# A change to a kernel

A Trainium2 kernel in raw Bass. Each change is traced through the code before it is run; then its result is given, and at the end why.

## The inputs

From the reference program:

~~~python
D_MODEL = 1024
BATCH = 1
SEQ = 1024
DEPTH = 1
DEC_BATCH = 8
DEC_SEQ = 16
PAST_LEN = 128
CHUNK = 64
MIX_WIDTH = D_MODEL
RMS_EPS = 1e-6
R_HEAD_DIM = 64
R_WIDTH = MIX_WIDTH // 2
R_HEADS = R_WIDTH // R_HEAD_DIM
R_DECAY_LORA = 64
R_AAA_LORA = 64
R_GATE_LORA = 160
P_RWKV = 3 * R_WIDTH + R_DECAY_LORA + R_AAA_LORA + R_GATE_LORA
R_SPLITS = (R_WIDTH, 2 * R_WIDTH, 3 * R_WIDTH, 3 * R_WIDTH + R_DECAY_LORA,
            3 * R_WIDTH + R_DECAY_LORA + R_AAA_LORA)
LN_X_EPS = 64e-5
L2_EPS = 1e-12
A_HEAD_DIM = 64
A_WIDTH = MIX_WIDTH - R_WIDTH
A_HEADS = A_WIDTH // A_HEAD_DIM
A_KV_HEADS = 2
A_GROUP = A_HEADS // A_KV_HEADS
A_KV_WIDTH = A_KV_HEADS * A_HEAD_DIM
A_SCALE = A_HEAD_DIM ** -0.5
WINDOW = 128
W_CHUNKS = WINDOW // CHUNK
BAND = (W_CHUNKS + 1) * CHUNK
P_TOTAL = P_RWKV + A_WIDTH + 2 * A_KV_WIDTH
PEER_HEADS = 8
PEER_QDIM = 256
PEER_HALF = PEER_QDIM // 2
N_KEYS = 128
N_EXPERTS = N_KEYS * N_KEYS
PEER_TOPK = 16
PEER_BLOCK = 256
~~~

The reference program's inputs, by name, type and shape:

~~~text
x_prompt: float32 [1, 1024, 1024]
x_sample: float32 [8, 16, 1024]
state_rwkv_shift: float32 [1, 8, 1, 1824]
state_rwkv_wkv: float32 [1, 8, 8, 64, 64]
cache_swa_k: float32 [1, 8, 128, 2, 64]
cache_swa_v: float32 [1, 8, 128, 2, 64]
norm_mix_g: float32 [1, 1024]
w_in: float32 [1, 1024, 2592]
rwkv_mu: float32 [1, 1824]
rwkv_w0: float32 [1, 512]
rwkv_w2: float32 [1, 64, 512]
rwkv_a0: float32 [1, 512]
rwkv_a2: float32 [1, 64, 512]
rwkv_g2: float32 [1, 160, 512]
rwkv_k_k: float32 [1, 512]
rwkv_k_a: float32 [1, 512]
rwkv_r_k: float32 [1, 8, 64]
rwkv_ln_w: float32 [1, 512]
rwkv_ln_b: float32 [1, 512]
attn_sinks: float32 [1, 8]
attn_out_g: float32 [1, 512]
w_out: float32 [1, 1024, 1024]
norm_ffn_g: float32 [1, 1024]
peer_w_q: float32 [1, 1024, 2048]
peer_key1: float32 [1, 128, 128]
peer_key2: float32 [1, 128, 128]
peer_down: float32 [1, 16384, 1024]
peer_up: float32 [1, 16384, 1024]
norm_final_g: float32 [1024]
~~~

## The kernel

This version passes the check below. Parts that the changes do not touch are left out, as marked.

~~~python
import math
from contextlib import ExitStack
import numpy as np
import concourse.bass as bass
from concourse import mybir
F32 = mybir.dt.float32
U32 = mybir.dt.uint32
ALU = mybir.AluOpType
ACT = mybir.ActivationFunctionType
AX = mybir.AxisListType
P = 128
D = 1024
SEQ = 1024
SAMPLES, STEPS = 8, 16
TOKENS = SEQ + SAMPLES * STEPS
TILES = TOKENS // P
PROMPT_TILES = SEQ // P
HEADS, HD = 8, 64
RW = HEADS * HD
LORA = 64
GLORA = 160
P_RWKV = 3 * RW + 2 * LORA + GLORA
Q0, K0, V0 = P_RWKV, P_RWKV + RW, P_RWKV + RW + 128
P_TOTAL = V0 + 128
KC = D // P
PAIRS = HEADS // 2
RMS_EPS = 1e-6
LN_EPS = 64e-5
L2_EPS = 1e-12
SCALE = HD ** -0.5
PGROUPS = 6
PG = P_TOTAL // PGROUPS
EXPERTS = 128 * 128
TOPK = 16
SLOTS = 8 * TOPK
TRI_I, TRI_X, TRI_S, IND, MASK2, MASKN, RC_COLS = 0, 128, 256, 384, 392, 648, 776
RKC, LNW, LNB, OUTG, SINK = 0, RW, 2 * RW, 3 * RW, 4 * RW
BC_COLS = 4 * RW + HEADS
NEG = -1e30
DVE_LINKS = 55
DVE_LINKS_SAMPLE = 58
ROUTE_LINKS = 43
END_LINKS = 5
class Signal:
    def __init__(self, ctx, nc, name, per=1, first=None):
        self.sem, self.per, self.first = ctx.enter_context(nc.semaphore(name)), per, first or per
    def due(self, t, k):
        return k if isinstance(t, int) and t == 0 else t * self.per + (self.first - self.per + k)
    def of(self, t):
        return self.first if isinstance(t, int) and t == 0 else self.per
class Link:
    def __init__(self, eng, ended, t):
        self.eng, self.ended, self.t, self.n = eng, ended, t, 0
    def __call__(self, ins):
        self.n += 1
        ins.then_inc(self.ended.sem, 1)
        self.eng.wait_ge(self.ended.sem, self.ended.due(self.t, self.n))
    def hold(self, ins, passed):
        self.n += 1
        ins.then_inc(self.ended.sem, 1)
        self.eng.wait_ge(self.ended.sem, self.ended.due(self.t, self.n)).then_inc(passed.sem, 1)
    def close(self):
        assert self.n == self.ended.of(self.t), (self.ended.sem, self.n, self.ended.of(self.t))
def row(vec):
    return vec.rearrange("(a n) -> a n", a=1)
def project(nc, A):
    with ExitStack() as ctx:
        def sb(name, shape, dt=F32):
            return ctx.enter_context(nc.sbuf_tensor("pj_" + name, shape, dt))
        def signal(name, per=1):
            return Signal(ctx, nc, name, per)
# ... lines 72 to 80 left out
        psT = ctx.enter_context(nc.psum_tensor("psT", [P, KC, P], F32))
        psP = ctx.enter_context(nc.psum_tensor("psP", [P, PGROUPS, 512], F32))
# ... lines 83 to 99 left out
        def _(sp):
            sp.dma_start(ident[:, :], A["ident"]).then_inc(const_loaded.sem, 16)
            sp.dma_start(gain[:, :], A["norm_mix_col"]).then_inc(const_loaded.sem, 16)
            def load(t, par, n):
                sp.wait_ge(squared.sem, t + 1)
                sp.wait_ge(transposed.sem, t + 1)
                sp.dma_start(x[:, par, :], A["x"][bass.ds(t * P, P), :]).then_inc(x_loaded[par].sem, 16)
            load(0, 0, 0)
            load(1, 1, 0)
# ... lines 109 to 120 left out
        def _(act):
# ... lines 122 to 125 left out
            def square(t, par, u):
                act.wait_ge(x_loaded[par].sem, 16 * u + 16)
                act.wait_ge(squared.sem, t + 2)
                act.activation(junk[:, :], x[:, par, :], ACT.Square,
                               accum_out=ssq[:, par:par + 1]).then_inc(squared.sem, 1)
                act.wait_ge(var_ready.sem, t + 1)
                act.activation(rstd[:, par:par + 1], ssq[:, par:par + 1], ACT.Sqrt).then_inc(std_ready.sem, 1)
            def evacuate(t, par, u):
                act.wait_ge(rstd_ready.sem, t + 1)
                act.wait_ge(stored[par].sem, 16 * u + 16)
                for g in range(0, PGROUPS, 2):
                    act.wait_ge(proj_done.sem, 12 + 6 * t + g + 1)
                    act.activation(pbuf[:, par, g * PG:(g + 1) * PG], psP[:, g, 0:PG], ACT.Copy,
                                   scale=rstd[:, par:par + 1]).then_inc(act_evac.sem, 1)
                act.wait_ge(act_evac.sem, 3 * t + 6)
                act.wait_ge(dve_evac.sem, 3 * t + 6)
                act.dma_start(out[bass.ds(P + t * P, P), :], pbuf[:, par, :]).then_inc(stored[par].sem, 16)
            square(0, 0, 0)
            with act.Fori(0, TILES // 2) as u:
# ... lines 145 to 150 left out
        def _(dve):
            dve.sem_inc(dve_evac.sem, 3)
            dve.wait_ge(const_loaded.sem, 32)
            def normalise(t, par, u):
                dve.wait_ge(squared.sem, t + 3)
                dve.tensor_scalar(ssq[:, par:par + 1], ssq[:, par:par + 1], 1.0 / D, RMS_EPS,
                                  ALU.mult, ALU.add).then_inc(var_ready.sem, 1)
                dve.wait_ge(transposed.sem, t + 3)
                dve.wait_ge(proj_done.sem, 6 * t + 6)
                for k in range(0, KC, 4):
                    dve.tensor_tensor(hT[:, par, k:k + 4, :], psT[:, k:k + 4, :],
                                      gain[:, k:k + 4].unsqueeze(2).to_broadcast([P, 4, P]),
                                      ALU.mult).then_inc(hT_ready.sem, 1)
                dve.wait_ge(std_ready.sem, t + 1)
                dve.reciprocal(rstd[:, par:par + 1], rstd[:, par:par + 1]).then_inc(rstd_ready.sem, 1)
            def evacuate(t, par, u):
                dve.wait_ge(rstd_ready.sem, t + 1)
                dve.wait_ge(stored[par].sem, 16 * u + 16)
                for g in range(1, PGROUPS, 2):
                    dve.wait_ge(proj_done.sem, 12 + 6 * t + g + 1)
                    dve.tensor_scalar(pbuf[:, par, g * PG:(g + 1) * PG], psP[:, g, 0:PG],
                                      rstd[:, par:par + 1], None, ALU.mult).then_inc(dve_evac.sem, 1)
            normalise(0, 0, 0)
            with dve.Fori(0, TILES // 2) as u:
# ... lines 175 to 182 left out
        def _(pe):
# ... lines 184 to 186 left out
            def transposes(t, par, u, first=False):
                pe.wait_ge(x_loaded[par].sem, 16 * u + 16)
                if not first:
                    pe.wait_ge(hT_ready.sem, 2 * t)
                for k in range(KC):
                    last = pe.transpose(psT[:, k, :], x[:, par, k * P:(k + 1) * P], ident[:, :])
                last.then_inc(transposed.sem, 1)
            def products(t, par, u):
                pe.wait_ge(hT_ready.sem, 2 * t + 2)
                for g in range(PGROUPS):
                    pe.wait_ge((dve_evac if g % 2 else act_evac).sem, 3 * t + g // 2 + 1)
                    for k in range(KC):
                        last = pe.matmul(psP[:, g, 0:PG], hT[:, par, k, :], w[:, k, g * PG:(g + 1) * PG],
                                         start=k == 0, stop=k == KC - 1)
                    last.then_inc(proj_done.sem, 1)
# ... lines 202 to 208 left out
            products(TILES - 1, 0, TILES // 2)
CAND = [(0, 1, 16), (1, 1, 8), (2, 1, 5), (3, 1, 4), (4, 1, 3), (5, 3, 2), (8, 8, 1)]
NCAND = sum(n * m for _, n, m in CAND)
RING = 6
GROUP = 2
GROUPS = SLOTS // GROUP
DIAGS = 4
WRING = 2
MARKS = 56
ON_VECTOR = [s for s in range(SLOTS) if s % RING == 5]
ON_PE = [s for s in range(SLOTS) if s % RING != 5]
class Experts:
    def __init__(self, group, last=None):
        self.group, self.last, self.done = group, last, 0
    def upto(self, mark):
        while self.group and self.done < min(GROUPS, GROUPS * mark // MARKS):
            self.group(self.done)
            self.done += 1
    def finish(self):
        self.upto(MARKS)
        if self.last:
            self.last()
def mix_and_route(nc, A):
    with ExitStack() as ctx:
        def sb(name, shape, dt=F32):
            return ctx.enter_context(nc.sbuf_tensor("mx_" + name, shape, dt))
        def flag(name, per=1, first=None):
            return Signal(ctx, nc, name, per, first)
        ident = sb("ident", [P, P])
# ... lines 238 to 256 left out
        work = sb("work", [P, RW])
# ... lines 258 to 260 left out
        fac = sb("fac", [P, 4, RW])
        bk = sb("bk", [P, 2, RW])
        arT = sb("arT", [P, PAIRS, 2 * P])
        bT = sb("bT", [P, PAIRS, P])
        kT = sb("kT", [P, PAIRS, P])
        pqb = sb("pqb", [P, 2, PAIRS, 2 * P])
        pqk = sb("pqk", [P, 2, PAIRS, 2 * P])
        y = sb("y", [P, RW])
        G = sb("G", [P, 4, PAIRS, P])
        H = sb("H", [P, 4, PAIRS, P])
        S = sb("S", [P, PAIRS, P])
        ast = sb("ast", [P, 8, HEADS])
        x2 = sb("x2", [P, D])
        tn = sb("tn", [P, D])
        best = sb("best", [P, 8, TOPK])
        gate = sb("gate", [P, 8, TOPK])
        expert = sb("expert", [P, SLOTS], U32)
        stat = sb("stat", [P, 4])
        def part(buf, at, shape):
            names = "abcd"[:len(buf.shape) - 1]
            flat = buf[tuple([slice(None)] * len(buf.shape))]
            if len(buf.shape) > 2:
                flat = flat.rearrange(f"p {' '.join(names)} -> p ({' '.join(names)})")
            n = math.prod(shape)
            flat = flat[:, at:at + n]
            if len(shape) == 2:
                flat = flat.rearrange("p (a b) -> p a b", b=shape[1])
            if len(shape) == 3:
                flat = flat.rearrange("p (a b c) -> p a b c", b=shape[1], c=shape[2])
            return flat
        pw, pwT = part(ex, 0, (2, HEADS, P)), part(fac, 0, (2, HEADS, P))
        X = part(p_cur, 0, (HEADS, P))
        rpT = part(p_cur, HEADS * P, (PAIRS, P))
        mu = part(pqb, 0, (P_RWKV,))
# ... lines 295 to 311 left out
        ps = ctx.enter_context(nc.psum_tensor("mx_ps", [P, 8, 512], F32))
        bank = lambda n: ps[:, n, :]
        banks = lambda n, m: ps[:, n:n + m, :].rearrange("p b n -> p (b n)")
        v_of = lambda h: xs[:, 2 * RW + h * HD:2 * RW + (h + 1) * HD]
        GB = (0, 1, 4, 5)
# ... lines 317 to 399 left out
        route_link = flag("route_dve_link", ROUTE_LINKS)
        passed = flag("dve_passed")
        handed = flag("handed")
        row_in = [flag(f"row_in{r}", 16 * len(range(r, SLOTS, RING))) for r in range(RING)]
        row_free = flag("row_free")
        dotted = flag("dotted", SLOTS)
        gelued = flag("gelued", GROUPS)
        coefs = flag("coefs", GROUPS)
        diags = flag("diags", len(ON_PE))
        pe_used = flag("pe_used", len(ON_PE))
        dve_used = flag("dve_used", len(ON_VECTOR))
# ... lines 411 to 416 left out
        def mix_sync(sp, t, m, src):
            sample = m["sample"]
            sp.wait_ge(tile_end.sem, tile_end.due(t, 4))
            sp.dma_start(p_cur[:, :], proj[bass.ds(P + src, P), :]).then_inc(p_in.sem, 16)
            sp.dma_start(xs[:, :], proj[bass.ds(P - 1 + src, P), 0:P_RWKV]).then_inc(prev_in.sem, 16)
            for dst, name in ((mu, "mu"), (w0a0[:, 0, :], "w0"), (w0a0[:, 1, :], "a0"), (kkc, "k_k"), (kac, "k_a")):
                sp.dma_start(dst, row(A[name]).to_broadcast([P, A[name].shape[0]])).then_inc(vec_in.sem, 16)
            if sample:
                sp.wait_ge(prev_in.sem, prev_in.due(t, 16))
                sp.dma_start(xs[0:P:STEPS, :], A["state_shift"]).then_inc(prev_fix.sem, 16)
                for b in range(SAMPLES):
                    sp.dma_start(m["kv"][:, b, 0:P], A["cache_k"][b]).then_inc(kv_in2.sem, 16)
                    sp.dma_start(m["kv"][:, b, P:2 * P], A["cache_v"][b]).then_inc(kv_in2.sem, 16)
                sp.dma_start(m["kv"][:, SAMPLES, :], proj[bass.ds(P + src, P), K0:P_TOTAL]).then_inc(kv_in.sem, 16)
                sp.dma_start(m["amask"][:, :], A["mask_sample"]).then_inc(mask_in.sem, 16)
                for n in range(SAMPLES):
# ... lines 433 to 443 left out
            else:
                sp.dma_start(m["kv"][:, :, :], proj[bass.ds(src, 2 * P), K0:P_TOTAL]
                             .rearrange("(n p) c -> p n c", p=P)).then_inc(kv_in.sem, 16)
                sp.dma_start(m["amask"][:, :], A["mask_prompt"][bass.ds(src, P), :]).then_inc(mask_in.sem, 16)
        def mix_scalar(act, t, m, slots):
            sample, nk = m["sample"], m["nk"]
# ... lines 450 to 467 left out
            act.wait_ge(lora_out.sem, lora_out.due(t, 2))
            act.activation(gate_r[:, :], bank(3), ACT.Copy).then_inc(gate_ready.sem, 1)
            slots.upto(5)
            act.wait_ge(cum_done.sem, cum_done.due(t, 1))
            act.activation(ex[:, 1, :], bank(4), ACT.Exp).then_inc(exps_ready.sem, 1)
            act.activation(ex[:, 2, :], bank(5), ACT.Exp, scale=-1.0).then_inc(exps_ready.sem, 1)
            act.activation(ex[:, 0, :], bank(5), ACT.Exp).then_inc(exps_ready.sem, 1)
            act.activation(ex[:, 3, :], bank(0), ACT.Exp).then_inc(exps_ready.sem, 1)
            act.activation(pc[:, :, :], blocks(ps[:, 1, 0:32], 8), ACT.Exp).then_inc(exps_ready.sem, 1)
            slots.upto(7)
            for n, dst in enumerate((arT[:, :, 0:P], arT[:, :, P:2 * P], bT[:, :, :], kT[:, :, :])):
                act.wait_ge(facT_out.sem, facT_out.due(t, n + 1))
                act.activation(dst, blocks(bank(2 + n), P), ACT.Copy).then_inc(facT_ready.sem, 1)
            for o in range(2):
                act.activation(X[:, 4 * o:4 * o + 4, 0:HD],
                               fac[:, 0, :].rearrange("p (q o c) -> p o q c", o=2, c=HD)[:, o], ACT.Copy)
            slots.upto(11)
            act.wait_ge(w0_out.sem, w0_out.due(t, 1))
            act.activation(X[:, :, HD:P], blocks(bank(4), HD), ACT.Copy).then_inc(x0_ready.sem, 1)
            for i in range(4):
                slots.upto(12 + i)
# ... lines 489 to 496 left out
            act.wait_ge(y0_out.sem, y0_out.due(t, 1))
            act.activation(y[:, :], bank(3), ACT.Copy).then_inc(y0_ready.sem, 1)
            for n in range(m["maps"]):
                slots.upto(18 + n)
# ... lines 501 to 513 left out
            act.activation(qT[:, :, :], blocks(bank(1), P), ACT.Copy)
            act.activation(m["keyT"], banks(m["kt_bank"], 3)[:, 0:nk * P], ACT.Copy).then_inc(qkT_ready.sem, 1)
            for h in range(HEADS):
                d = h % m["deep"]
                slots.upto(29 + h)
                act.wait_ge(max_ready.sem, max_ready.due(t, h + 1))
                act.activation(m["sc"][d], m["sc"][d], ACT.Exp, bias=ast[:, 2, h:h + 1],
                               scale=SCALE, accum_out=ast[:, 3, h:h + 1]).then_inc(pr_ready.sem, 1)
                act.wait_ge(prT_out.sem, prT_out.due(t, h + 1))
                act.activation(m["prT"][d], banks(m["prT_bank"][d], m["sc_banks"])[:, 0:nk * P],
                               ACT.Copy).then_inc(prT_ready.sem, 1)
            slots.upto(37)
            act.wait_ge(sink_in.sem, sink_in.due(t, 1))
# ... lines 527 to 530 left out
        def mix_vector(dve, t, m, slots):
            link = Link(dve, dve_link, t)
            sample, nk = m["sample"], m["nk"]
            B = lambda c, n: bc[:, c:c + n]
# ... lines 535 to 549 left out
            link(dve.tensor_tensor(work[:, :], kk[:, :], kk[:, :], ALU.mult))
            dve.tensor_reduce(small[:, 0, :], h3(work[:, :]), AX.X, ALU.add).then_inc(kk_ss.sem, 1)
            slots.upto(3)
            dve.wait_ge(lora_out.sem, lora_out.due(t, 1))
# ... lines 554 to 614 left out
            def state_map(n):
                dve.wait_ge(gh_out.sem, gh_out.due(t, n + 1))
                b = m["column"](n)
                for o in range(2):
                    s = slice(o * HD, (o + 1) * HD)
                    for q in range(PAIRS):
                        ins = dve.scalar_tensor_tensor(out=G[s, n % 4, q, s], in0=ident2[s, :],
                                                       scalar=pc[s, q, b:b + 1],
                                                       in1=ps[s, GB[n % 4], q * HD:(q + 1) * HD],
                                                       op0=ALU.mult, op1=ALU.add)
                ins.then_inc(g_ready.sem, 1)
            def next_state(n):
                dve.wait_ge(st_out.sem, st_out.due(t, n + 1))
                dve.wait_ge(h_ready.sem, h_ready.due(t, n + 1))
                if sample and n:
                    dve.wait_ge(s_stored.sem, 32 * n)
                dve.tensor_tensor(m["S_next"][:, :, :], blocks(bank(2 + n % 2), P), H[:, n % 4, :, :], ALU.add)\
                   .then_inc(s_ready.sem, 1)
# ... lines 633 to 690 left out
        def mix_tensor(pe, t, m, slots):
# ... lines 692 to 701 left out
            pe.matmul(bank(1), loraT[:, 0:P], w2a2[:, 0:RW], start=True, stop=True)
            pe.matmul(bank(2), loraT[:, 0:P], w2a2[:, RW:], start=True, stop=True).then_inc(lora_out.sem, 1)
            pe.matmul(bank(3), loraT[:, P:2 * P], g2a[:, :], start=True, stop=False)
            pe.matmul(bank(3), loraT[0:GLORA - P, 2 * P:3 * P], g2b[:, :], start=False, stop=True)\
# ... lines 706 to 724 left out
            pe.wait_ge(facT_ready.sem, facT_ready.due(t, 4))
            def products(left, o, first, done):
                for q in range(PAIRS):
                    last = pe.matmul(ps[:, first + q // 2, (q % 2) * 256:(q % 2) * 256 + 256],
                                     left[half(o), q, :], arT[half(o), q, :], start=True, stop=True)
                last.then_inc(done.sem, 1)
            products(bT, 0, 0, pb_out)
            products(bT, 1, 2, pb_out)
# ... lines 733 to 802 left out
            def state_product(n):
                for q in range(PAIRS):
                    last = pe.matmul(ps[:, 2 + n % 2, q * P:(q + 1) * P], G[:, n % 4, q, :], S[:, q, :],
                                     start=True, stop=True)
                last.then_inc(st_out.sem, 1)
# ... lines 808 to 844 left out
            def scores(h):
                g = h // 4
                if h >= m["deep"]:
                    pe.wait_ge(max_ready.sem, max_ready.due(t, h + 1 - m["deep"]))
                for n in range(0, nk, 4):
                    w = min(4, nk - n) * P
                    last = pe.matmul(ps[:, m["sc_bank"][h % m["deep"]] + n // 4, 0:w], qT[half(g), h % 4, :],
                                     m["keyT"][half(g), n * P:n * P + w], start=True, stop=True)
                last.then_inc(sc_out.sem, 1)
# ... lines 854 to 875 left out
        def w_block(n):
            return A["w_out"][n * P:(n + 1) * P, :] if n < KC else A["w_q"][n - KC]
        def route_sync(sp, t, xrow):
            sp.wait_ge(cat_ready.sem, cat_ready.due(t, 1))
            sp.dma_start(x2[:, :], A["x"][bass.ds(xrow, P), :]).then_inc(x_in.sem, 16)
            sp.dma_start(gain, row(A["norm_ffn"]).to_broadcast([P, D])).then_inc(gain_in.sem, 16)
            for n in range(24):
                if n >= WRING:
                    sp.wait_ge(w_used.sem, w_used.due(t, n - WRING + 1))
                sp.dma_start(wring[:, n % WRING, :], w_block(n)).then_inc(w_loaded[n % WRING].sem, 16)
        def route_scalar(act, t, slots):
            blocks = lambda ap: ap.rearrange("p (a n) -> p a n", n=P)
            slots.upto(39)
            act.wait_ge(mT_out.sem, mT_out.due(t, 1))
            act.activation(aT, blocks(banks(0, 2)), ACT.Copy).then_inc(mT_ready.sem, 1)
            slots.upto(42)
            act.wait_ge(ssq_ready.sem, ssq_ready.due(t, 1))
            act.activation(stat[:, 1:2], stat[:, 1:2], ACT.Sqrt).then_inc(std_ready.sem, 1)
            slots.upto(43)
            act.wait_ge(tT_out.sem, tT_out.due(t, 1))
            act.activation(aT, blocks(banks(0, 2)), ACT.Copy).then_inc(tT_ready.sem, 1)
            for g in range(4):
                slots.upto(44 + g)
                act.wait_ge(q_out.sem, q_out.due(t, g + 1))
                act.activation(s12[:, 4 * g:4 * g + 4, :], blocks(bank(2 + g)), ACT.Copy).then_inc(q_ready.sem, 1)
            slots.upto(48)
            for g in range(4):
                act.wait_ge(sco_out.sem, sco_out.due(t, g + 1))
                act.activation(s12[:, 4 * g:4 * g + 4, :], blocks(bank(g)), ACT.Copy).then_inc(sco_ready.sem, 1)
            slots.upto(55)
            act.wait_ge(smax_in.sem, smax_in.due(t, 1))
# ... lines 907 to 909 left out
            def weights(n):
                pe.wait_ge(w_loaded[n % WRING].sem, w_loaded[n % WRING].due(t, 16 * (n // WRING + 1)))
                return wring[:, n % WRING, :]
# ... lines 913 to 1037 left out
            link(dve.tensor_tensor(gate[:, :, :], gate[:, :, :],
                                   gsum[:, 1, :].unsqueeze(2).to_broadcast([P, 8, TOPK]), ALU.mult))
            link.close()
        none = Experts(None)
        with ExitStack() as own:
            def sb1(name, shape):
                return own.enter_context(nc.sbuf_tensor("st_" + name, shape, F32))
            NK = SAMPLES + 1
# ... lines 1046 to 1056 left out
            def _(sp):
# ... lines 1058 to 1067 left out
                for dst, src in loads:
                    sp.dma_start(dst, src).then_inc(consts.sem, 16)
                sp.wait_ge(consts.sem, 16 * len(loads))
                sp.sem_inc(tile_end.sem, 1)
                copies = ((A["shift_prompt"], proj[P + SEQ - 1:P + SEQ, 0:P_RWKV]),
# ... lines 1073 to 1079 left out
                for dst, src in copies:
                    sp.dma_start(dst, src).then_inc(consts.sem, 16)
                mix_sync(sp, 0, m, SEQ)
                sp.wait_ge(s_stored.sem, 32 * SAMPLES)
                sp.wait_ge(consts.sem, 16 * (len(loads) + len(copies)))
            @block.scalar
            def _(act):
                act.sem_inc(tile_end.sem, 1)
                mix_scalar(act, 0, m, none)
            @block.vector
            def _(dve):
                for z in (S[:, :, :], m["S_next"][:, :, :], w2a2[0:LORA, RW:], w2a2[LORA:P, 0:RW], G[:, :, :, :]):
                    dve.memset(z, 0.0)
                dve.memset(H[:, :, :, :], 0.0).then_inc(passed.sem, 1)
                dve.wait_ge(passed.sem, 1)
                dve.sem_inc(tile_end.sem, 1)
                mix_vector(dve, 0, m, none)
            @block.tensor
            def _(pe):
                pe.sem_inc(tile_end.sem, 1)
                mix_tensor(pe, 0, m, none)
        with ExitStack() as own:
            def sb2(name, shape, dt=F32):
                return own.enter_context(nc.sbuf_tensor("ex_" + name, shape, dt))
# ... lines 1104 to 1115 left out
            ge = sb2("ge", [P, SLOTS])
            coef = sb2("coef", [P, SLOTS])
            diag = sb2("diag", [P, DIAGS, P])
            rows = sb2("rows", [P, RING, 2 * D])
            def experts_gpsimd(pool, t):
                pool.wait_ge(handed.sem, handed.due(t, 1)).then_inc(row_free.sem, 1)
                for s in range(SLOTS):
                    if s >= RING:
                        used = dve_used if s in ON_VECTOR else pe_used
                        n = (ON_VECTOR if s in ON_VECTOR else ON_PE).index(s - RING)
                        credit = 1 if s in ON_VECTOR else DIAGS
                        pool.wait_ge(used.sem, used.due(t, n + 1 + credit)).then_inc(row_free.sem, 1)
                    pool.indirect_dma_start(rows[:, s % RING, :], None, A["experts"],
                                            bass.IndirectOffsetOnAxis(expert_c[:, s:s + 1], 0))\
                        .then_inc(row_in[s % RING].sem, 16)
            def experts_scalar(act, t):
                def diagonals(g):
                    act.wait_ge(coefs.sem, coefs.due(t, g + 1))
                    for s in range(g * GROUP, (g + 1) * GROUP):
                        if s in ON_PE:
                            n = ON_PE.index(s)
                            act.wait_ge(pe_used.sem, pe_used.due(t, n + 1))
                            act.activation(diag[:, n % DIAGS, :], ident[:, :], ACT.Copy, scale=coef[:, s:s + 1])\
                               .then_inc(diags.sem, 1)
                def group(g):
                    c = slice(g * GROUP, (g + 1) * GROUP)
                    act.wait_ge(dotted.sem, dotted.due(t, (g + 1) * GROUP))
                    act.activation(ge[:, c], u[:, c], ACT.Gelu).then_inc(gelued.sem, 1)
                    if g:
                        diagonals(g - 1)
                def last():
                    diagonals(GROUPS - 1)
                    act.wait_ge(ssq2_ready.sem, ssq2_ready.due(t, 1))
                    act.activation(stat[:, 3:4], stat[:, 3:4], ACT.Sqrt).then_inc(std2_ready.sem, 1)
                return Experts(group, last)
            def experts_tensor(pe, t):
                def add(g):
                    for s in range(g * GROUP, (g + 1) * GROUP):
                        if s in ON_PE:
                            n = ON_PE.index(s)
                            pe.wait_ge(diags.sem, diags.due(t, n + 1))
                            for c in range(2):
                                last = pe.matmul(bank(6 + c), diag[:, n % DIAGS, :],
                                                 rows[:, s % RING, D + c * 512:D + (c + 1) * 512],
                                                 start=n == 0, stop=n == len(ON_PE) - 1)
                            last.then_inc(pe_used.sem, 1)
                def group(g):
                    if g:
                        add(g - 1)
                return Experts(group, lambda: add(GROUPS - 1))
            def experts_vector(dve, t):
                dve.wait_ge(y_stored.sem, y_stored.due(t, 16))
                dve.tensor_copy(gate_c[:, :], gate[:, :, :].rearrange("p h k -> p (h k)"))
                dve.tensor_copy(expert_c[:, :], expert[:, :]).then_inc(handed.sem, 1)
                dve.tensor_copy(tnc[:, :], tn[:, :])
                dve.tensor_copy(x2c[:, :], x2[:, :]).then_inc(end_link.sem, 1)
                dve.wait_ge(end_link.sem, end_link.due(t, 1))
                def coefficients(g):
                    c = slice(g * GROUP, (g + 1) * GROUP)
                    dve.wait_ge(gelued.sem, gelued.due(t, g + 1))
                    dve.tensor_tensor(coef[:, c], ge[:, c], gate_c[:, c], ALU.mult).then_inc(coefs.sem, 1)
                    for s in range(g * GROUP, (g + 1) * GROUP):
                        if s in ON_VECTOR:
                            dve.wait_ge(coefs.sem, coefs.due(t, g + 1))
                            dve.wait_ge(dve_used.sem, dve_used.due(t, ON_VECTOR.index(s) + 1))
                            dve.scalar_tensor_tensor(out=x2c[:, :], in0=rows[:, s % RING, D:2 * D],
                                                     scalar=coef[:, s:s + 1], in1=x2c[:, :],
                                                     op0=ALU.mult, op1=ALU.add).then_inc(dve_used.sem, 1)
                def group(g):
                    for s in range(g * GROUP, (g + 1) * GROUP):
                        r = s % RING
                        dve.wait_ge(row_in[r].sem, row_in[r].due(t, 16 * (s // RING + 1)))
                        dve.tensor_tensor_reduce(out=rows[:, r, 0:D], in0=rows[:, r, 0:D], in1=tnc[:, :],
                                                 scale=1.0, scalar=0.0, op0=ALU.mult, op1=ALU.add,
                                                 accum_out=u[:, s:s + 1]).then_inc(dotted.sem, 1)
                    if g:
                        coefficients(g - 1)
                def last():
                    coefficients(GROUPS - 1)
                    link = Link(dve, end_link, t)
                    link.n = 1
                    dve.wait_ge(dve_used.sem, dve_used.due(t, len(ON_VECTOR) + 1))
                    dve.wait_ge(pe_used.sem, pe_used.due(t, len(ON_PE) + DIAGS))
                    link(dve.tensor_tensor(x2c[:, :], x2c[:, :], banks(6, 2), ALU.add))
                    link(dve.tensor_tensor_reduce(out=tnc[:, :], in0=x2c[:, :], in1=x2c[:, :], scale=1.0, scalar=0.0,
                                                  op0=ALU.mult, op1=ALU.add, accum_out=stat[:, 2:3]))
                    dve.tensor_scalar(stat[:, 3:4], stat[:, 2:3], 1.0 / D, RMS_EPS, ALU.mult, ALU.add)\
                       .then_inc(ssq2_ready.sem, 1)
                    dve.wait_ge(std2_ready.sem, std2_ready.due(t, 1))
                    link(dve.reciprocal(stat[:, 3:4], stat[:, 3:4]))
                    link(dve.scalar_tensor_tensor(out=tnc[:, :], in0=x2c[:, :], scalar=stat[:, 3:4], in1=gain_f[:, :],
                                                  op0=ALU.mult, op1=ALU.mult))
                    dve.sem_inc(y_ready.sem, 1)
                    link.close()
                return Experts(group, last)
            def store_y(sp, t):
                sp.wait_ge(y_ready.sem, y_ready.due(t, 1))
                sp.dma_start(A["y"][bass.ds(t * P, P), :], tnc[:, :]).then_inc(y_stored.sem, 16)
            block = own.enter_context(nc.Block())
            T = PROMPT_TILES
# ... lines 1216 to 1235 left out
            @block.gpsimd
            def _(pool):
                with pool.Fori(0, T + 1) as t:
                    experts_gpsimd(pool, t)
            @block.scalar
            def _(act):
                route_scalar(act, 0, none)
                act.sem_inc(tile_end.sem, 1)
                with act.Fori(0, T) as t:
                    slots = experts_scalar(act, t)
                    mix_scalar(act, t + 1, m, slots)
                    route_scalar(act, t + 1, slots)
                    slots.finish()
                    act.wait_ge(std2_ready.sem, std2_ready.due(t, 1))
                    act.sem_inc(tile_end.sem, 1)
                experts_scalar(act, T).finish()
# ... lines 1252 to 1266 left out
            def _(pe):
                pe.sem_inc(pe_used.sem, DIAGS)
                route_tensor(pe, 0, none)
                pe.sem_inc(tile_end.sem, 1)
                with pe.Fori(0, T) as t:
                    slots = experts_tensor(pe, t)
                    mix_tensor(pe, t + 1, m, slots)
                    route_tensor(pe, t + 1, slots)
                    slots.finish()
                    pe.wait_ge(pe_used.sem, pe_used.due(t, len(ON_PE) + DIAGS))
                    pe.sem_inc(tile_end.sem, 1)
                experts_tensor(pe, T).finish()
def build(nc, A):
    A["proj"] = nc.dram_tensor("proj_rows", (P + TOKENS, P_TOTAL), F32, kind="Internal").ap()
    project(nc, A)
    mix_and_route(nc, A)
def shape_constants():
    i = np.arange(P)
    tok, col = i[:, None], i[None, :]
    rc = np.zeros((2, P, RC_COLS), np.float32)
    decay = np.float32(-math.exp(-0.5))
    for v, c in enumerate((32, STEPS)):
        same = tok // c == col // c
        rc[v, :, TRI_I:TRI_I + P] = decay * (same & (tok <= col))
        rc[v, :, TRI_X:TRI_X + P] = decay * (same & (tok < col))
        rc[v, :, TRI_S:TRI_S + P] = decay * (same & (tok > col))
        rc[v, :, IND:IND + P // c] = decay * (tok // c == np.arange(P // c)[None, :])
        rc[v, :, MASK2:MASK2 + P] = same & (tok < col)
        rc[v, :, MASK2 + P:MASK2 + 2 * P] = same & (tok <= col)
        rc[v, :, MASKN:MASKN + P] = same & (tok > col)
    rowm = np.stack([(i // STEPS) % 2 == 0, (i // STEPS) % 2 == 1], 1).astype(np.float32)
    colm = np.broadcast_to(rowm.T[None], (P, 2, P)).astype(np.float32)
    key = np.arange(2 * P)[None, :] - P
    mp = np.zeros((PROMPT_TILES, P, 2 * P), np.float32)
    for t in range(PROMPT_TILES):
        qc, kc = (t * P + tok) // 64, (t * P + key) // 64
        mp[t] = np.where((kc >= qc - 2) & (kc <= qc) & (kc >= 0), 0, NEG)
    cached = np.arange(SAMPLES * P)[None, :] // P == tok // STEPS
    new = col // STEPS == tok // STEPS
    ms = np.where(np.concatenate([cached, new], 1), 0, NEG).astype(np.float32)
    return {
        "ident": np.eye(P, dtype=np.float32),
        "ident2": np.concatenate([np.eye(HD, dtype=np.float32)] * 2, 0),
        "rc": rc, "rowm": rowm, "colm": np.ascontiguousarray(colm),
        "mask_prompt": mp.reshape(-1, 2 * P), "mask_sample": ms,
        "iota": np.arange(NCAND, dtype=np.float32),
    }
OUTPUTS = {
# ... lines 1315 to 1318 left out
def kernel(**inputs):
# ... lines 1320 to 1326 left out
    arrays = {
# ... lines 1328 to 1338 left out
        "cache_k": a["cache_swa_k"][0].reshape(SAMPLES, P, 128),
        "cache_v": a["cache_swa_v"][0].reshape(SAMPLES, P, 128),
        "key1T": np.ascontiguousarray(a["peer_key1"][0].T), "key2T": np.ascontiguousarray(a["peer_key2"][0].T),
        "experts": np.concatenate([a["peer_down"][0], a["peer_up"][0]], 1),
    }
    arrays.update(shape_constants())
    nc = bacc.Bacc("TRN2", target_bir_lowering=False, num_devices=1)
    A = {name: nc.dram_tensor(name, x.shape, F32, kind="ExternalInput").ap() for name, x in arrays.items()}
    A.update({name: nc.dram_tensor(name, shape, F32, kind="ExternalOutput").ap() for name, shape in OUTPUTS.items()})
# ... lines 1348 to 1357 left out
~~~

## The check

Each version is built for the chip and then run in the instruction-level simulator with its race detector on. The run must end, and the outputs must be finite and agree with the reference within bounds. A version can fail by a data race, a semaphore race, a deadlock, NaN or inf, wrong values, a read of memory that it has not written, or a refusal by the build. The simulator fills memory that was never written with NaN and refuses most reads of bytes that still belong to an earlier tile. The race detector takes semaphore waits and drains, with what follows from them, as order. Queue order serves between TensorE's matmuls and transposes, except in the row-tile case below; on another engine it does not order a compute instruction's write after an earlier compute instruction's read, whatever the distance. It also counts as data races, when nothing orders them, two engines on one PSUM bank and 32-partition quadrant, reads included; two matmuls from different row tiles of one tiling mode into one bank and quadrant; and two Pool instructions in which different Q7 cores both read or both write the same 16 partitions, the cores being counted from each operand's start partition. A wait on an engine's compute instruction covers its earlier compute instructions. Most reads of SBUF or PSUM bytes last written under another tensor's name are refused, padding included.

## Change 1, to the kernel above

~~~diff
--- before.py
+++ after.py
@@ -209,25 +209,28 @@
             products(TILES - 1, 0, TILES // 2)
 CAND = [(0, 1, 16), (1, 1, 8), (2, 1, 5), (3, 1, 4), (4, 1, 3), (5, 3, 2), (8, 8, 1)]
 NCAND = sum(n * m for _, n, m in CAND)
-RING = 6
-GROUP = 2
-GROUPS = SLOTS // GROUP
-DIAGS = 4
+DOWN_RING, UP_RING = 6, 8
+UP_LAG = 2
+DIAGS = 8
 WRING = 2
 MARKS = 56
-ON_VECTOR = [s for s in range(SLOTS) if s % RING == 5]
-ON_PE = [s for s in range(SLOTS) if s % RING != 5]
+ON_VECTOR = [s for s in range(SLOTS) if s % 6 == 5]
+ON_PE = [s for s in range(SLOTS) if s % 6 != 5]
 class Experts:
-    def __init__(self, group, last=None):
-        self.group, self.last, self.done = group, last, 0
+    def __init__(self, *work, last=None):
+        self.work, self.last, self.mark, self.done = work, last, 0, [0] * len(work)
     def upto(self, mark):
-        while self.group and self.done < min(GROUPS, GROUPS * mark // MARKS):
-            self.group(self.done)
-            self.done += 1
+        while self.mark < mark:
+            self.mark += 1
+            for n, (run, lag) in enumerate(self.work):
+                end = SLOTS * max(0, min(self.mark - lag, MARKS)) // MARKS
+                if end > self.done[n]:
+                    run(range(self.done[n], end))
+                    self.done[n] = end
     def finish(self):
-        self.upto(MARKS)
-        if self.last:
-            self.last()
+        self.upto(MARKS + 2)
+        assert all(n == SLOTS for n in self.done)
+        self.last()
 def mix_and_route(nc, A):
     with ExitStack() as ctx:
         def sb(name, shape, dt=F32):
@@ -261,8 +264,7 @@
         fac = sb("fac", [P, 4, RW])
         bk = sb("bk", [P, 2, RW])
         arT = sb("arT", [P, PAIRS, 2 * P])
-        bT = sb("bT", [P, PAIRS, P])
-        kT = sb("kT", [P, PAIRS, P])
+        bkT = sb("bkT", [P, 2, PAIRS, P])
         pqb = sb("pqb", [P, 2, PAIRS, 2 * P])
         pqk = sb("pqk", [P, 2, PAIRS, 2 * P])
         y = sb("y", [P, RW])
@@ -270,8 +272,6 @@
         H = sb("H", [P, 4, PAIRS, P])
         S = sb("S", [P, PAIRS, P])
         ast = sb("ast", [P, 8, HEADS])
-        x2 = sb("x2", [P, D])
-        tn = sb("tn", [P, D])
         best = sb("best", [P, 8, TOPK])
         gate = sb("gate", [P, 8, TOPK])
         expert = sb("expert", [P, SLOTS], U32)
@@ -288,6 +288,8 @@
             if len(shape) == 3:
                 flat = flat.rearrange("p (a b c) -> p a b c", b=shape[1], c=shape[2])
             return flat
+        bT, kT = bkT[:, 0, :, :], bkT[:, 1, :, :]
+        x2, tn = part(bkT, 0, (D,)), part(bk, 0, (D,))
         pw, pwT = part(ex, 0, (2, HEADS, P)), part(fac, 0, (2, HEADS, P))
         X = part(p_cur, 0, (HEADS, P))
         rpT = part(p_cur, HEADS * P, (PAIRS, P))
@@ -400,11 +402,12 @@
         route_link = flag("route_dve_link", ROUTE_LINKS)
         passed = flag("dve_passed")
         handed = flag("handed")
-        row_in = [flag(f"row_in{r}", 16 * len(range(r, SLOTS, RING))) for r in range(RING)]
+        down_in = [flag(f"down_in{r}", 16 * len(range(r, SLOTS, DOWN_RING))) for r in range(DOWN_RING)]
+        up_in = [flag(f"up_in{r}", 16 * len(range(r, SLOTS, UP_RING))) for r in range(UP_RING)]
         row_free = flag("row_free")
         dotted = flag("dotted", SLOTS)
-        gelued = flag("gelued", GROUPS)
-        coefs = flag("coefs", GROUPS)
+        gelued = flag("gelued", SLOTS)
+        coefs = flag("coefs", SLOTS)
         diags = flag("diags", len(ON_PE))
         pe_used = flag("pe_used", len(ON_PE))
         dve_used = flag("dve_used", len(ON_VECTOR))
@@ -475,7 +478,7 @@
             act.activation(ex[:, 3, :], bank(0), ACT.Exp).then_inc(exps_ready.sem, 1)
             act.activation(pc[:, :, :], blocks(ps[:, 1, 0:32], 8), ACT.Exp).then_inc(exps_ready.sem, 1)
             slots.upto(7)
-            for n, dst in enumerate((arT[:, :, 0:P], arT[:, :, P:2 * P], bT[:, :, :], kT[:, :, :])):
+            for n, dst in enumerate((arT[:, :, 0:P], arT[:, :, P:2 * P], bT, kT)):
                 act.wait_ge(facT_out.sem, facT_out.due(t, n + 1))
                 act.activation(dst, blocks(bank(2 + n), P), ACT.Copy).then_inc(facT_ready.sem, 1)
             for o in range(2):
@@ -1038,7 +1041,7 @@
             link(dve.tensor_tensor(gate[:, :, :], gate[:, :, :],
                                    gsum[:, 1, :].unsqueeze(2).to_broadcast([P, 8, TOPK]), ALU.mult))
             link.close()
-        none = Experts(None)
+        none = Experts()
         with ExitStack() as own:
             def sb1(name, shape):
                 return own.enter_context(nc.sbuf_tensor("st_" + name, shape, F32))
@@ -1116,53 +1119,61 @@
             ge = sb2("ge", [P, SLOTS])
             coef = sb2("coef", [P, SLOTS])
             diag = sb2("diag", [P, DIAGS, P])
-            rows = sb2("rows", [P, RING, 2 * D])
+            down = sb2("down_rows", [P, DOWN_RING, D])
+            up = sb2("up_rows", [P, UP_RING, D])
             def experts_gpsimd(pool, t):
+                def gather(dst, table, s, arrived):
+                    pool.indirect_dma_start(dst, None, table, bass.IndirectOffsetOnAxis(expert_c[:, s:s + 1], 0))\
+                        .then_inc(arrived.sem, 16)
                 pool.wait_ge(handed.sem, handed.due(t, 1)).then_inc(row_free.sem, 1)
-                for s in range(SLOTS):
-                    if s >= RING:
-                        used = dve_used if s in ON_VECTOR else pe_used
-                        n = (ON_VECTOR if s in ON_VECTOR else ON_PE).index(s - RING)
-                        credit = 1 if s in ON_VECTOR else DIAGS
-                        pool.wait_ge(used.sem, used.due(t, n + 1 + credit)).then_inc(row_free.sem, 1)
-                    pool.indirect_dma_start(rows[:, s % RING, :], None, A["experts"],
-                                            bass.IndirectOffsetOnAxis(expert_c[:, s:s + 1], 0))\
-                        .then_inc(row_in[s % RING].sem, 16)
+                for s in range(SLOTS + UP_LAG):
+                    if s < SLOTS:
+                        if s >= DOWN_RING:
+                            pool.wait_ge(dotted.sem, dotted.due(t, s - DOWN_RING + 1)).then_inc(row_free.sem, 1)
+                        gather(down[:, s % DOWN_RING, :], A["down"], s, down_in[s % DOWN_RING])
+                    v = s - UP_LAG
+                    if v >= 0:
+                        if v >= UP_RING:
+                            old = v - UP_RING
+                            if old in ON_VECTOR:
+                                pool.wait_ge(dve_used.sem, dve_used.due(t, ON_VECTOR.index(old) + 1 + 1))\
+                                    .then_inc(row_free.sem, 1)
+                            else:
+                                pool.wait_ge(pe_used.sem, pe_used.due(t, ON_PE.index(old) + 1 + DIAGS))\
+                                    .then_inc(row_free.sem, 1)
+                        gather(up[:, v % UP_RING, :], A["up"], v, up_in[v % UP_RING])
             def experts_scalar(act, t):
-                def diagonals(g):
-                    act.wait_ge(coefs.sem, coefs.due(t, g + 1))
-                    for s in range(g * GROUP, (g + 1) * GROUP):
+                def coefficients(slots):
+                    for s in slots:
+                        act.wait_ge(dotted.sem, dotted.due(t, s + 1))
+                        act.activation(ge[:, s:s + 1], u[:, s:s + 1], ACT.Gelu).then_inc(gelued.sem, 1)
+                    for s in slots:
+                        act.wait_ge(gelued.sem, gelued.due(t, s + 1))
+                        act.activation(coef[:, s:s + 1], ge[:, s:s + 1], ACT.Copy, scale=gate_c[:, s:s + 1])\
+                           .then_inc(coefs.sem, 1)
+                    for s in slots:
                         if s in ON_PE:
                             n = ON_PE.index(s)
+                            act.wait_ge(coefs.sem, coefs.due(t, s + 1))
                             act.wait_ge(pe_used.sem, pe_used.due(t, n + 1))
                             act.activation(diag[:, n % DIAGS, :], ident[:, :], ACT.Copy, scale=coef[:, s:s + 1])\
                                .then_inc(diags.sem, 1)
-                def group(g):
-                    c = slice(g * GROUP, (g + 1) * GROUP)
-                    act.wait_ge(dotted.sem, dotted.due(t, (g + 1) * GROUP))
-                    act.activation(ge[:, c], u[:, c], ACT.Gelu).then_inc(gelued.sem, 1)
-                    if g:
-                        diagonals(g - 1)
                 def last():
-                    diagonals(GROUPS - 1)
                     act.wait_ge(ssq2_ready.sem, ssq2_ready.due(t, 1))
                     act.activation(stat[:, 3:4], stat[:, 3:4], ACT.Sqrt).then_inc(std2_ready.sem, 1)
-                return Experts(group, last)
+                return Experts((coefficients, 1), last=last)
             def experts_tensor(pe, t):
-                def add(g):
-                    for s in range(g * GROUP, (g + 1) * GROUP):
+                def add(slots):
+                    for s in slots:
                         if s in ON_PE:
-                            n = ON_PE.index(s)
+                            n, r = ON_PE.index(s), s % UP_RING
+                            pe.wait_ge(up_in[r].sem, up_in[r].due(t, 16 * (s // UP_RING + 1)))
                             pe.wait_ge(diags.sem, diags.due(t, n + 1))
                             for c in range(2):
-                                last = pe.matmul(bank(6 + c), diag[:, n % DIAGS, :],
-                                                 rows[:, s % RING, D + c * 512:D + (c + 1) * 512],
+                                last = pe.matmul(bank(6 + c), diag[:, n % DIAGS, :], up[:, r, c * 512:(c + 1) * 512],
                                                  start=n == 0, stop=n == len(ON_PE) - 1)
                             last.then_inc(pe_used.sem, 1)
-                def group(g):
-                    if g:
-                        add(g - 1)
-                return Experts(group, lambda: add(GROUPS - 1))
+                return Experts((add, 2), last=lambda: None)
             def experts_vector(dve, t):
                 dve.wait_ge(y_stored.sem, y_stored.due(t, 16))
                 dve.tensor_copy(gate_c[:, :], gate[:, :, :].rearrange("p h k -> p (h k)"))
@@ -1170,28 +1181,24 @@
                 dve.tensor_copy(tnc[:, :], tn[:, :])
                 dve.tensor_copy(x2c[:, :], x2[:, :]).then_inc(end_link.sem, 1)
                 dve.wait_ge(end_link.sem, end_link.due(t, 1))
-                def coefficients(g):
-                    c = slice(g * GROUP, (g + 1) * GROUP)
-                    dve.wait_ge(gelued.sem, gelued.due(t, g + 1))
-                    dve.tensor_tensor(coef[:, c], ge[:, c], gate_c[:, c], ALU.mult).then_inc(coefs.sem, 1)
-                    for s in range(g * GROUP, (g + 1) * GROUP):
-                        if s in ON_VECTOR:
-                            dve.wait_ge(coefs.sem, coefs.due(t, g + 1))
-                            dve.wait_ge(dve_used.sem, dve_used.due(t, ON_VECTOR.index(s) + 1))
-                            dve.scalar_tensor_tensor(out=x2c[:, :], in0=rows[:, s % RING, D:2 * D],
-                                                     scalar=coef[:, s:s + 1], in1=x2c[:, :],
-                                                     op0=ALU.mult, op1=ALU.add).then_inc(dve_used.sem, 1)
-                def group(g):
-                    for s in range(g * GROUP, (g + 1) * GROUP):
-                        r = s % RING
-                        dve.wait_ge(row_in[r].sem, row_in[r].due(t, 16 * (s // RING + 1)))
-                        dve.tensor_tensor_reduce(out=rows[:, r, 0:D], in0=rows[:, r, 0:D], in1=tnc[:, :],
+                def dots(slots):
+                    for s in slots:
+                        r = s % DOWN_RING
+                        dve.wait_ge(down_in[r].sem, down_in[r].due(t, 16 * (s // DOWN_RING + 1)))
+                        dve.tensor_tensor_reduce(out=down[:, r, :], in0=down[:, r, :], in1=tnc[:, :],
                                                  scale=1.0, scalar=0.0, op0=ALU.mult, op1=ALU.add,
                                                  accum_out=u[:, s:s + 1]).then_inc(dotted.sem, 1)
-                    if g:
-                        coefficients(g - 1)
+                def add(slots):
+                    for s in slots:
+                        if s in ON_VECTOR:
+                            n, r = ON_VECTOR.index(s), s % UP_RING
+                            dve.wait_ge(up_in[r].sem, up_in[r].due(t, 16 * (s // UP_RING + 1)))
+                            dve.wait_ge(coefs.sem, coefs.due(t, s + 1))
+                            dve.wait_ge(dve_used.sem, dve_used.due(t, n + 1))
+                            dve.scalar_tensor_tensor(out=x2c[:, :], in0=up[:, r, :], scalar=coef[:, s:s + 1],
+                                                     in1=x2c[:, :], op0=ALU.mult, op1=ALU.add)\
+                               .then_inc(dve_used.sem, 1)
                 def last():
-                    coefficients(GROUPS - 1)
                     link = Link(dve, end_link, t)
                     link.n = 1
                     dve.wait_ge(dve_used.sem, dve_used.due(t, len(ON_VECTOR) + 1))
@@ -1207,7 +1214,7 @@
                                                   op0=ALU.mult, op1=ALU.mult))
                     dve.sem_inc(y_ready.sem, 1)
                     link.close()
-                return Experts(group, last)
+                return Experts((dots, 0), (add, 2), last=last)
             def store_y(sp, t):
                 sp.wait_ge(y_ready.sem, y_ready.due(t, 1))
                 sp.dma_start(A["y"][bass.ds(t * P, P), :], tnc[:, :]).then_inc(y_stored.sem, 16)
@@ -1339,7 +1346,7 @@
         "cache_k": a["cache_swa_k"][0].reshape(SAMPLES, P, 128),
         "cache_v": a["cache_swa_v"][0].reshape(SAMPLES, P, 128),
         "key1T": np.ascontiguousarray(a["peer_key1"][0].T), "key2T": np.ascontiguousarray(a["peer_key2"][0].T),
-        "experts": np.concatenate([a["peer_down"][0], a["peer_up"][0]], 1),
+        "down": a["peer_down"][0], "up": a["peer_up"][0],
     }
     arrays.update(shape_constants())
     nc = bacc.Bacc("TRN2", target_bir_lowering=False, num_devices=1)
~~~

### Trace

1. Hunks in order.
- Constants: `RING`/`GROUP` give way to `DOWN_RING, UP_RING = 6, 8`, `UP_LAG = 2`, and `DIAGS` goes 4 to 8. `ON_VECTOR`/`ON_PE` keep the same members. `Experts` now takes (run, lag) pairs.
- Buffers: `bT`, `kT` become halves of `bkT`; `x2` becomes a view of `bkT`, `tn` a view of `bk`.
- Flags: `row_in` splits into `down_in[6]`, `up_in[8]`; `gelued`, `coefs` count 128 per tile.
- `mix_scalar`: `bT`, `kT` destinations become views. `none = Experts()`.
- `rows` splits into `down` and `up`. Pool gathers twice per slot.
- ACT now computes `coef`; PE reads `up`; DVE splits into `dots` and `add`.
- Host: `experts` splits into `down`, `up`.

2. Counts. `ON_VECTOR` is 5, 11, ..., 125: 21 slots. `ON_PE` holds 107. With end = 128*(mark-lag)//56, marks 1, 2, 3 give 2, 4, 6 slots, mark 28 gives 64 and mark 56 gives 128. `finish` goes to mark 58, so lag 2 reaches 56 and lag 0 is clamped by `min(..., MARKS)`. All entries of `done` reach 128 and the assertion holds. `none` has no work, and `finish` is called only on objects that have a `last`; PE's is `lambda: None`.

3. View shapes. `bkT` is 2*4*128 = 1024 elements, exactly D; `bk` is 2*512 = 1024. `bkT[:, 0, :, :]` leaves [P, 4, 128], which suits `left[half(o), q, :]` and the ACT destination. The names of the underlying tensors are `mx_bkT` and `mx_bk` for every access, so nothing is read under a foreign name.

4. Can `x2` be overwritten while live? The DVE reads it in `tensor_copy(x2c, x2).then_inc(end_link.sem, 1)` and then waits on `end_link`. ACT's `bT`/`kT` write in `mix_scalar(t+1)` needs `facT_out`, from PE transposes of factors that the DVE forms later in its queue. That wait also covers the earlier read of `tn`, and hence the DVE's own next write of `bk`. Closed by `dve.wait_ge(end_link.sem, ...)`.

5. Is `bkT` still being read when `route_sync` loads `x2`? The load waits on `cat_ready`. PE reads `bT` and `kT` in `products`, ahead of state maps and attention on its queue, and PE matmuls complete in program order. The producer of `cat_ready`, the last readers of `bk`, and the aliases after `mu` stand in left-out parts of kernel, mix_tensor, mix_vector and route_vector. The printed order of phases puts those readers first; nothing printed contradicts it.

6. Pool order and down slots. Trip s=0: gather down 0; v=-2 gathers nothing. s=2: down 2, then up 0. s=6: waits `dotted` 1, so slot 0 was reduced before row 0 is refilled, then up 4. s=10: waits `dotted` 5, down 10; v=8, old=0 is on PE with n=0, so the wait is `pe_used` 0+1+8 = 9: eight initial credits plus one use. s=15: v=13, old=5 is vector, `dve_used` 2. The last trip, s=129, gathers only up 127, with old=119 in `ON_VECTOR` at index 19: wait 21, one credit plus 20 uses. All correct if the DVE's initial credit of 1 exists; its line is left out, yet the final wait `len(ON_VECTOR) + 1`, unchanged, shows it.

7. Arrival semaphores. `up_in[r]` rises 256 per tile, `down_in[0]` by 22*16 = 352 and `down_in[2]` by 21*16 = 336, matching `range`. Could two gathers in flight share one semaphore, against the warning of the Trainium skill on DMA completion counts? Down s+6 follows `dotted` of s, and up v+8 follows the use of v. Each use itself followed its full arrival. At a tile boundary the first gathers wait `handed`, which the DVE raises after `last` waited for all uses. No two increments compete.

8. ACT coefficients. Gelu of slot s waits `dotted` s+1; the DVE wrote `gate_c` before its `end_link` wait and before any dot, so `scale=gate_c[:, s:s+1]` is ordered. That [P,1] fp32 pointer scale is legal. The second ACT op waits `gelued` s+1, so the same-engine dependency has its semaphore. The diagonal waits `coefs` s+1.

9. Overwrites in the next tile, since the queue does not order a write after a read here. `ge`: slot 127 is on PE, so ACT waited `coefs` 128, covering every `ge` and `gate_c` read. `coef`: read by ACT diagonals and DVE adds. ACT waits its own `std2_ready` before the next trip, covering its reads, and that Sqrt followed `ssq2_ready`, which follows the DVE's `dve_used` wait. `gate_c` and `expert_c`: the DVE's rewrite follows `pe_used` 107+8, which implies every diagonal, hence coef 127 and the PE-side arrivals; vector-side arrivals were waited on by DVE itself. `u`: the same chain.

10. `diag` with 8 slots: for n=0 the wait is `pe_used` 1, met by credits; n=8 waits 9, PE's first use. `pe.sem_inc(pe_used.sem, DIAGS)` uses the new value. In `add` on DVE, n=0 meets the credit; n=1 waits 2, ordering the chain through `x2c`.

11. Does the interleaving deadlock? Let D(M)=16M//7. DVE dots at mark M reach slot s ≤ D(M)-1, whose down gather stands behind up s-3, needing use of s-11. Three marks span at most 7 slots, four at most 10, so PE must have reached mark M-2 and the DVE's own add of mark M-1 suffices. ACT at M needs dots of M-1 and, for diagonals eight PE slots (9 or 10 slots) back, PE at M-2. PE and DVE adds at M need ACT at M-1. Up a sits behind down a+2, which needs only dot a-4, and needs use of a-8, reached three marks earlier. Formerly DVE and PE could need ACT at the same mark M, so each requirement has become looser or stayed equal, whatever mix waits lie between.

12. PSUM banks 6 and 7: the first matmul of the next tile needs `diags`, hence `dotted`, which the DVE raises only after `link(dve.tensor_tensor(x2c, x2c, banks(6, 2)))` had completed. Matmul width is 512 fp32, one bank.

13. Space: `x2` and `tn` free 8 KiB, `diag` adds 2, and rows go from 48 to 24+32 = 56. Net growth is 2 KiB per partition in the second block; the total cannot be formed.

14. Values: `down` and `up` hold the former halves of `experts`, the indices are the same, and each product keeps its operands. The order of sums on PE and on the DVE is unchanged.

15. Weighing: no printed line gives a fault. The riskiest new access is the `x2`/`tn` overlay; its crossing into the next tile is closed by the `end_link` wait after both copies, while its start rests on `cat_ready` and unseen lines. The forecast is a pass, with residual doubt on hidden aliases and on space.

Verdict before the run: it passes the check (chance of passing: 80 in 100).

### Result

The version passed the check.

## Why change 1 passed

A near version deadlocked:

~~~text
DeadlockException: Deadlock detected!
simulate(): machine quiescent with 15 timeline(s) still parked — deadlock:
  Core 0: PE waits for ACT, ACT waits for DVE, DVE waits for PE.
  The program has branches, so an instruction said to be still to come may never run.
  Core 0: PE is stuck at I-8213 (Matmult, kernel.py:1171): diags (Sem221) is 11 and must be >= 12. ACT I-3656 (Activation, kernel.py:1157) adds 1 on each pass of its loop, and ACT is stuck in that loop at I-3839; 213 more instructions would add to it.
[cut]
~~~

From that version to this one:

~~~diff
--- before.py
+++ after.py
@@ -219,14 +219,16 @@
 class Experts:
     def __init__(self, *work, last=None):
-        self.work, self.last, self.done = work, last, [0] * len(work)
+        self.work, self.last, self.mark, self.done = work, last, 0, [0] * len(work)
     def upto(self, mark):
-        for n, (run, lag) in enumerate(self.work):
-            end = SLOTS * max(0, mark - lag) // MARKS
-            if end > self.done[n]:
-                run(range(self.done[n], end))
-                self.done[n] = end
+        while self.mark < mark:
+            self.mark += 1
+            for n, (run, lag) in enumerate(self.work):
+                end = SLOTS * max(0, min(self.mark - lag, MARKS)) // MARKS
+                if end > self.done[n]:
+                    run(range(self.done[n], end))
+                    self.done[n] = end
     def finish(self):
-        for n, (run, _) in enumerate(self.work):
-            run(range(self.done[n], SLOTS))
+        self.upto(MARKS + 2)
+        assert all(n == SLOTS for n in self.done)
         self.last()
 def mix_and_route(nc, A):
~~~

Likely the riskiest place is how `upto` splits the work when a call jumps several marks. `mix_scalar` prints `slots.upto(7)` and then `slots.upto(11)`. `while self.mark < mark` with `self.mark += 1` runs one mark at a time: mark 8 gives ACT slots 13 to 15, which need `dotted` 16, supplied by DVE dots of mark 7.

The near version turned the jump into one `run(range(13, 22))`. `coefficients` finishes a loop of `dotted` waits before any diagonal, so slot 13's diagonal needed 22 dots. The message fits. PE waits for `diags` 12 while it is 11. Slots 0 to 12, ACT's share through mark 7, contain exactly 11 PE slots, and the twelfth is slot 13. ACT waits for DVE and DVE for PE, so DVE cannot supply the later dots. The instruction where DVE stands is cut, so its exact wait is not known.

The same stepping keeps DVE's `dots` and `add` alternating. A large `dots` batch ahead of its adds could outrun the rings, because down s stands behind up s-3, which needs use of slot s-11 (not run on its own).

The deciding rule comes from the code and the message: a batch must not demand later work before releasing what its supplier waits for.

On a chip. No chip run of this version is shown, and a pass in the simulator leaves that open.

The trace in hindsight. The forecast was right. Step 11 decided it: its one-mark bounds recount correctly (seven slots in three marks, ten in four, reuse 9 or 10 slots back). They hold only because marks are run singly, and the step never quotes `while self.mark < mark` nor tries the jump 7 to 11. Its "whatever mix waits lie between" is therefore unproved, since the mix waits and DVE and PE `upto` calls are largely left out. Steps 5 and 6 also rest on left-out lines, for the overlay's start and DVE's credit. The pass settles, for the simulator, the doubts on hidden aliases and space.

To carry over. When work is interleaved across engines by marks, expand a call that jumps several marks and check that no batch waits for all its inputs before releasing an output that its supplier needs, directly or through another engine, before it can supply those inputs.
